# A change to a kernel

A Trainium2 kernel in Tile for eight cores. Each change is traced through the code before it is run; then its result is given, and at the end why.

## The inputs

From the reference program:

~~~python
D_MODEL = 1024
BATCH = 1
SEQ = 512
DEPTH = 2
N_MIXERS = 2
D_FF = ((8 * D_MODEL // 3 + 127) // 128) * 128
HALF_STEP = 0.5
RMS_EPS = 1e-6
MASK_VALUE = -1e30
NSA_HEAD_DIM = 64
NSA_HEADS = D_MODEL // NSA_HEAD_DIM
NSA_KV_HEADS = NSA_HEADS // 4
NSA_GROUP = NSA_HEADS // NSA_KV_HEADS
CMP_BLOCK = 32
CMP_STRIDE = 16
CMP_HIDDEN = NSA_HEAD_DIM
SEL_BLOCK = 64
N_SELECT = 16
WINDOW = 512
Q_BLOCK = 32
FORCED_SCORE = 1e4
NSA_IN = NSA_HEADS * NSA_HEAD_DIM + 6 * NSA_KV_HEADS * NSA_HEAD_DIM + 3 * NSA_HEADS
RWKV_HEAD_DIM = 64
RWKV_HEADS = D_MODEL // RWKV_HEAD_DIM
DECAY_LORA = max(32, int(round(1.8 * D_MODEL ** 0.5 / 32)) * 32)
AAA_LORA = max(32, int(round(1.8 * D_MODEL ** 0.5 / 32)) * 32)
GATE_LORA = max(32, int(round(0.6 * D_MODEL ** 0.8 / 32)) * 32)
GN_EPS = 64e-5
RWKV_IN = 3 * D_MODEL + DECAY_LORA + AAA_LORA + GATE_LORA
kernel_name = 'hybrid_nsa_rwkv7_macaron_sandwich'
_first_inputs = setup_float32
_narrow_inputs = setup_float32
~~~

The reference program's inputs, by name, type and shape, before any split over the cores:

~~~text
x: bfloat16 [1, 512, 1024]
ffn1_norm_pre: bfloat16 [2, 1024]
ffn1_w_gu: bfloat16 [2, 1024, 5632]
ffn1_w_down: bfloat16 [2, 2816, 1024]
ffn1_norm_post: bfloat16 [2, 1024]
mix_norm_pre: bfloat16 [2, 1024]
nsa_w_in: bfloat16 [1, 1024, 2608]
nsa_pe_k: bfloat16 [1, 32, 64]
nsa_w_ck1: bfloat16 [1, 32, 64, 64]
nsa_w_ck2: bfloat16 [1, 64, 64]
nsa_pe_v: bfloat16 [1, 32, 64]
nsa_w_cv1: bfloat16 [1, 32, 64, 64]
nsa_w_cv2: bfloat16 [1, 64, 64]
nsa_w_out: bfloat16 [1, 1024, 1024]
rwkv_mu: bfloat16 [1, 6, 1024]
rwkv_w_in: bfloat16 [1, 1024, 3360]
rwkv_w0: bfloat16 [1, 1024]
rwkv_w_w2: bfloat16 [1, 64, 1024]
rwkv_a0: bfloat16 [1, 1024]
rwkv_w_a2: bfloat16 [1, 64, 1024]
rwkv_w_g2: bfloat16 [1, 160, 1024]
rwkv_k_k: bfloat16 [1, 1024]
rwkv_k_a: bfloat16 [1, 1024]
rwkv_r_k: bfloat16 [1, 16, 64]
rwkv_gn_w: bfloat16 [1, 1024]
rwkv_gn_b: bfloat16 [1, 1024]
rwkv_w_out: bfloat16 [1, 1024, 1024]
mix_norm_post: bfloat16 [2, 1024]
ffn2_norm_pre: bfloat16 [2, 1024]
ffn2_w_gu: bfloat16 [2, 1024, 5632]
ffn2_w_down: bfloat16 [2, 2816, 1024]
ffn2_norm_post: bfloat16 [2, 1024]
~~~

## The kernel

This version passes the check below. Parts that the changes do not touch are left out, as marked.

~~~python
import math
import ml_dtypes
import numpy as np
import concourse.bass as bass
import concourse.tile as tile
from concourse import mybir
ACT = mybir.ActivationFunctionType
ALU = mybir.AluOpType
AX = mybir.AxisListType
BF = mybir.dt.bfloat16
F32 = mybir.dt.float32
NEG = -1e30
S = 512
HT = 128
NCH = S // HT
J = HT // 8
NP = HT // 128
FS = 352
MT = [(0, 128), (128, 128), (256, 96)]
# ... lines 20 to 22 left out
def input_shard_spec():
    eight = ("core_a", "core_b", "hbm")
    return {
# ... lines 26 to 34 left out
        "rwkv_gn_b": (None, eight),
        "rwkv_r_k": (None, eight, None),
        "rwkv_w_w2": (None, None, eight),
# ... lines 38 to 43 stand in the diff
    eye = np.eye(128, dtype=np.float32)
    head = np.kron(np.eye(2), np.ones((64, 64)))
    i = np.arange(128)
# ... lines 47 to 61 left out
    parts = [
# ... lines 63 to 65 left out
        ("m_su", both(low.T)), ("m_iu", both(low.T + np.eye(64))), ("eye64", both(np.eye(64))),
# ... lines 67 to 73 left out
    big = _bf(np.concatenate([a for _, a in parts], 1))
    first = _bf(np.concatenate([eye, np.ones((128, 128)) / 1024.0], 1))
# ... lines 76 to 87 left out
    for c in range(8):
        for h in range(2):
            s = np.float32(2.0 ** (-8.0 * (2 * c + h + 1) / 16))
            rest = s
            for j in range(3):
                b = np.float32(_bf(rest))
# ... lines 94 to 112 stand in the diff
    big_d = nc.inline_tensor(big_np, name="c_big")
    first_d = nc.inline_tensor(first_np, name="c_first")
    kaug_d = nc.inline_tensor(kaug_np, name="c_kaug")
# ... lines 116 to 119 left out
    V, A, T = nc.vector, nc.scalar, nc.tensor
    from contextlib import ExitStack
    with ExitStack() as es:
        pool = es.enter_context(tc.sbuf_pool(name="keep", bufs=1))
        work = es.enter_context(tc.sbuf_pool(name="work", bufs=2))
        psum = es.enter_context(tc.psum_pool(name="psum", bufs=1))
        def keep(name, shape, dt=BF):
            return pool.tile(shape, dt, name=name)
        def wk(tag, shape, dt=BF, bufs=2):
            return work.tile(shape, dt, name=tag, tag=tag, bufs=bufs)
        def ps(shape, dt=F32):
            return psum.tile(shape, dt, name="ps", tag="ps", bufs=6)
        def px(shape, dt=F32):
# ... lines 133 to 138 stand in the diff
        xa = [wr2[:].rearrange("p k f -> p (k f)")[:, 1024 * t:1024 * t + 1024] for t in range(4)]
        for t in range(4):
            ld(out=xa[t], in_=ins["x"][0, 128 * t:128 * t + 128, :])
        first = keep("first", [128, 256])
        grow = keep("grow", [12, 1024])
        nc.scalar.dma_start(out=first[:], in_=first_d[:, :])
        GI = {}
        gains = ["ffn1_norm_pre", "ffn1_norm_post", "mix_norm_pre", "mix_norm_post", "ffn2_norm_pre", "ffn2_norm_post"]
        for n, k in enumerate(gains):
# ... lines 148 to 151 left out
        queue = []
        gates = []
        def paced(inst):
            if gates:
                tc.add_manual_dep(inst.ins, gates[-1].name,
                                  mybir.DependencyInfo(mybir.DependencyClass.Sync, mybir.DependencyReason.DATA),
                                  reason="paced load")
        def load_gu(l, w, half):
            if half == 0:
                wgu[l, w] = pool.tile([128, 8, 2 * FS], BF, name=f"wgu{l}{w}", tag=f"wgu{w}", bufs=1)
            src = ins[f"ffn{w}_w_gu"][l]
            paced(ld(out=wgu[l, w][:, :, half * FS:(half + 1) * FS],
                     in_=src[:, bass.ds(pid * FS + half * 2816, FS)].rearrange("(k p) f -> p k f", p=128)))
        def load_dn(l, w):
            wdn[l, w] = pool.tile([128, 3, 1024], BF, name=f"wdn{l}{w}", tag=f"wdn{w}", bufs=1)
# ... lines 167 to 169 left out
        def queue_ffn(l, w):
            queue.append(lambda: load_gu(l, w, 0))
            queue.append(lambda: load_gu(l, w, 1))
            queue.append(lambda: load_dn(l, w))
# ... lines 174 to 178 left out
        for c in range(NCH):
            ld(out=xs[J * c:J * c + J, :], in_=ins["x"][0, bass.ds(pid * J + c * HT, J), :])
# ... lines 181 to 185 left out
        ident = first[:, 0:128]
        mean1024 = first[:, 128:256]
# ... lines 188 to 192 left out
        for j, base in enumerate([1536, 2048, 1024, 1280, 1792, 2304]):
# ... lines 194 to 211 left out
        qaug = [keep(f"qaug{c}", [73, 2, HT]) for c in range(NCH)]
        for c in range(NCH):
            ld(out=qaug[c][64:73, :, :],
               in_=qrows_d[bass.ds(pid * 9, 9), :].rearrange("r (h q) -> r h q", h=2))
        wno = keep("wno", [128, 1024])
        ld(out=wno[:], in_=ins["nsa_w_out"][0])
        queue_ffn(0, 2)
# ... lines 219 to 222 left out
        wg2 = keep("wg2", [128, 2, 128])
        rrow = keep("rrow", [7, 128])
        RI = {}
        for n, k in enumerate(["rwkv_w0", "rwkv_a0", "rwkv_k_k", "rwkv_k_a", "rwkv_gn_w", "rwkv_gn_b", "rwkv_r_k"]):
            RI[k] = n
        wro = keep("wro", [128, 1024])
# ... lines 229 to 238 left out
        def load_rest():
            paced(ld(out=wl2[0:64, :], in_=ins["rwkv_w_w2"][0]))
            paced(ld(out=wl2[64:128, :], in_=ins["rwkv_w_a2"][0]))
# ... lines 242 to 251 stand in the diff
        NSEM = 2 * NCH * 6
        cc = es.enter_context(tc.collective(
            replica_groups=GR, shared_outs=[t[:] for t in agb + a2d], sems=NSEM))
# ... lines 255 to 258 left out
        def bc_tok(g):
            return g.unsqueeze(2).to_broadcast([128, 8, J])
        def v3(t):
            return t.rearrange("p (d j) -> p d j", j=J)
        gt = keep("gt", [128, 8, 18], F32)
        pg = px([128, 8, 2], BF)
# ... lines 265 to 267 left out
        hres = [None] * NCH
        uc = keep("uc", [128, 8, S + 1])
        def first_norm(t):
            sq = wk("x_sq", [128, 1024], BF, bufs=1)
            ss = wk("x_ss", [128, 1], F32, bufs=4)
            A.activation(sq[:], xa[t], ACT.Square, accum_out=ss[:])
            A.activation(ss[:], ss[:], ACT.Ln, bias=RMS_EPS, scale=1.0 / 1024)
# ... lines 275 to 280 stand in the diff
                ks = slice(4 * half, 4 * half + 4)
                for d in range(4 * half, 4 * half + 4):
# ... lines 283 to 288 stand in the diff
                T.transpose(pt[:, d, :], xs[:, 128 * d:128 * d + 128], ident[0:64, 0:64])
            for c in range(NCH):
                h = wk(f"h{c}", [128, HT], F32)
                V.tensor_copy(v3(h[:]), pt[:, :, J * c:J * c + J])
                hres[c] = h
            pgr = px([128, 8, 12], BF)
# ... lines 295 to 301 left out
        ghalf = keep("ghalf", [128, 8, 4], F32)
        def gain(k, l):
            if k.startswith("ffn") and k.endswith("post"):
# ... lines 305 to 313 stand in the diff
            ln = wk("ln" + tag, [128, J], F32)
            A.activation(ln[:], pm[:], ACT.Ln, bias=RMS_EPS)
            rs = wk("rs" + tag, [128, J], F32)
            A.activation(rs[:], ln[:], ACT.Exp, scale=-0.5)
            return rs[:].unsqueeze(1).to_broadcast([128, 8, J])
# ... lines 319 to 327 stand in the diff
        def a2a_send(c, src):
            sem = next_sem()
            inc = cc.remote_dma_broadcast_einops(a2d[c][:], src[:], remote_sem=sem, rearrange="R p S f -> S p R f")
            cc.wait_inc(sem, inc, acquire=[a2d[c][:]])
        def reduce_and_norm(c, gpost):
            acc = px([128, HT])
            for r in range(8):
# ... lines 335 to 343 stand in the diff
            V.tensor_tensor(h[:], t[:], hres[c][:], op=ALU.add)
            hres[c] = h
        def final_send(c):
            hb = wk(f"hb{c}", [128, HT], BF, bufs=1)
            G = HT // 128
# ... lines 349 to 369 stand in the diff
            if evac_i[0] % 2:
                if scale is None:
                    A.copy(o, i)
                else:
                    A.mul(o, i, scale)
            else:
                if scale is None:
                    V.tensor_copy(o, i)
                else:
                    V.tensor_scalar(o, i, scale, None, op0=ALU.mult)
        def project_out(c, pieces):
# ... lines 381 to 405 stand in the diff
                V.tensor_scalar(e[:sz], e[:sz], 1e18, None, op0=ALU.min)
                q = wk("ffl", [128, HT], F32, bufs=3)
                A.activation(q[:sz], e[:sz], ACT.Ln, bias=1.0)
                s = wk("ffs", [128, HT], BF, bufs=3)
                A.activation(s[:sz], q[:sz], ACT.Exp, scale=-1.0)
# ... lines 411 to 418 stand in the diff
        vsel = [keep(f"vsel{b}", [128, 4, 65]) for b in range(2)]
        ngate = keep("gates", [128, 4, 6], F32)
        pbias = keep("pbias", [128, 2], F32)
        validf = keep("validf", [128, 2], F32)
        def nsa_prepare():
            for c in range(NCH):
                nc.gpsimd.memset(vcmps[c][:, 64:65], 1.0)
            for b in range(2):
                nc.gpsimd.memset(vsel[b][:, :, 64:65], 1.0)
            V.tensor_copy(validf[:], con("valid"))
            pp = px([128, 32], BF)
            T.transpose(pp[:], per[:], ident[0:32, 0:32])
            pet = keep("pet", [128, 32])
            V.tensor_copy(pet[:], pp[:])
            pb = px([128, 1])
            for i in range(32):
                T.matmul(pb[:], wck[:, i, :], pet[:, i:i + 1], start=i == 0, stop=i == 31)
            V.tensor_copy(pbias[:, 0:1], pb[:])
            V.tensor_scalar(pbias[:, 1:2], pb[:], -1.0, None, op0=ALU.mult)
        def nsa(c):
            q = qaug[c]
            lo = c * HT
            def proj(col, dst):
                for k in range(8):
                    T.matmul(dst, wn[:, k, col:col + 128], uview(c, k), start=k == 0, stop=k == 7)
            pq = ps([128, HT])
            proj(0, pq[:])
            A.mul(q[0:64, 0, :], pq[0:64, :], 0.125)
            V.tensor_scalar(q[0:64, 1, :], pq[64:128, :], 0.125, None, op0=ALU.mult)
            pk = ps([128, HT])
            proj(128, pk[:])
            A.copy(kaug[1][0:64, lo:lo + HT], pk[0:64, :])
            V.tensor_copy(kaug[2][0:64, lo:lo + HT], pk[64:128, :])
# ... lines 452 to 457 stand in the diff
            for k in range(8):
                T.matmul(pv[:], uc[:, k, 1 + lo:1 + lo + HT], wn[:, k, 384:518], start=k == 0, stop=k == 7)
            evac(vsel[0][:, c, 0:64], pv[:, 0:64])
            evac(vsel[1][:, c, 0:64], pv[:, 64:128])
            ge = wk("ge", [128, 6], F32)
# ... lines 463 to 468 stand in the diff
            ph = ps([128, 16])
            for i in range(32):
                st = 16 * n0 + i
                T.matmul(ph[:, 0:nn], wck[:, i, :], kcvc[:, st:st + 16 * (nn - 1) + 1:16], start=i == 0, stop=i == 31)
            ce = wk("ce", [128, 16], F32)
            A.activation(ce[:, 0:nn], ph[:, 0:nn], ACT.Exp, scale=-1.0, bias=pbias[:, 1:2])
# ... lines 475 to 486 stand in the diff
            for h in range(2):
                T.matmul(p0[:, h, 0:n1], q[:, h, :], kaug[0][:, 0:n1], start=True, stop=False)
                T.matmul(p0[:, h, 0:n1], ident, con("mc")[:, 32 * c:32 * c + n1], start=False, stop=True)
            V.tensor_reduce(nm[:, :, 0:1], p0[:, :, 0:n1], AX.X, ALU.max, negate=True)
            per = max(1, 2 * (256 // nk)) if nk <= 256 else 1
            hb = [(h, b) for h in range(2) for b in (1, 2)]
            for g in range(0, 4, per):
                p1 = ps([128, per, nk])
                for i, (h, b) in enumerate(hb[g:g + per]):
                    T.matmul(p1[:, i, :], q[:, h, :], kaug[b][:, 0:nk], start=True, stop=False)
                    T.matmul(p1[:, i, nk - 128:nk], ident, con("tri_qk"), start=False, stop=True)
                if per == 4:
                    V.tensor_reduce(nm[:, :, 1:3], p1[:].rearrange("p (h b) k -> p h b k", h=2), AX.X, ALU.max, negate=True)
# ... lines 500 to 509 stand in the diff
                     con("mct")[0:32, lo:lo + HT].unsqueeze(1).to_broadcast([32, 2, HT]), start=False, stop=True)
            pcb = wk("pcb", [32, 2, HT])
            A.activation(pcb[0:n1], pc0[0:n1], ACT.Exp)
            prob = []
            for kb in range(c + 1):
                p2 = ps([128, 2, 2, HT])
                for b in (1, 2):
                    T.matmul(p2[:, b - 1], kaug[b][:, 128 * kb:128 * kb + 128], q[:], start=True, stop=kb < c)
                    if kb == c:
                        T.matmul(p2[:, b - 1], ident, con("tri_kq").unsqueeze(1).to_broadcast([128, 2, 128]),
                                 start=False, stop=True)
# ... lines 521 to 526 stand in the diff
                for b in range(2):
                    for kb in range(c + 1):
                        T.matmul(po[:, h, 1 + b, :], prob[kb][:, b, h, :], vsel[b][:, kb, :], start=kb == 0, stop=kb == c)
# ... lines 530 to 533 left out
                V.tensor_tensor(sc[:, :, 0], sc[:, :, 0], validf[:], op=ALU.mult)
            og = wk("og", [128, 2, 3, 64])
            V.tensor_tensor(og[:], po[:, :, :, 0:64], sc[:].unsqueeze(3).to_broadcast([128, 2, 3, 64]), op=ALU.mult)
# ... lines 537 to 547 stand in the diff
            pg2 = px([128, 8, 18], BF)
            nc.gpsimd.memset(uc[:, :, 0:1], 0.0)
            for d in range(8):
                T.transpose(pg2[:, d, 0:6], mu[:, 128 * d:128 * d + 128], ident[0:6, 0:6])
            V.tensor_copy(gt[:, :, 12:18], pg2[:, :, 0:6])
            cols = [(0, 128, 0), (128, 128, 1), (256, 128, 2), (384, 64, 3), (448, 64, 4), (512, 160, 5)]
            mub = keep("mub", [128, 8, 6])
# ... lines 555 to 563 stand in the diff
            V.tensor_copy(rv[:, 0:7], pr[:])
            V.tensor_scalar(rv[:, 7:8], rv[:, 0:1], -1.0, None, op0=ALU.mult)
            V.tensor_scalar(rv[:, 8:9], rv[:, 1:2], -1.0, None, op0=ALU.mult)
            V.tensor_scalar(rv[:, 9:10], rv[:, 3:4], -1.0, 1.0, op0=ALU.mult, op1=ALU.add)
            s32 = wk("s32", [128, 64], F32)
            sb = wk("sb", [128, 64], BF, bufs=6)
            nc.gpsimd.memset(s32[:], 0.0)
            nc.gpsimd.memset(sb[:], 0.0)
            Sst[0] = (s32, sb)
        def rwkv(c):
            lo = c * HT
# ... lines 575 to 580 stand in the diff
                    T.matmul(dst, wr2[:, k, o:o + w], uc[:, k, lo:lo + HT], start=False, stop=k == 7)
            def f32(n, bufs=2):
                return wk("rw_" + n, [128, HT], F32, bufs=bufs)
            def b16(n, bufs=2):
                return wk("rw_" + n, [128, HT], BF, bufs=bufs)
            def sigmoid(dst, src, e, l, scale=1.0, bias=None, mul=1.0, rows=slice(0, 128)):
                if bias is None:
# ... lines 588 to 593 left out
            pwa = ps([128, HT])
            proj(384, 128, pwa[:])
            e0, l0 = f32("e", 2), f32("l", 2)
            th = b16("th")
            sigmoid(th[0:64], pwa[0:64, :], e0, l0, scale=2.0, mul=2.0, rows=slice(0, 64))
            V.tensor_scalar(th[0:64], th[0:64], -1.0, None, op0=ALU.add)
            V.tensor_copy(th[64:128], pwa[64:128, :])
            pkk = ps([128, HT])
            proj(128, 128, pkk[:])
            k32 = f32("k32")
# ... lines 604 to 609 stand in the diff
            V.tensor_scalar(ssm[:], pss[:], 1e-24, None, op0=ALU.max)
            A.activation(ssm[:], ssm[:], ACT.Ln, scale=float(2 ** 20))
            rn = f32("rn")
            A.activation(rn[:], ssm[:], ACT.Exp, scale=-0.5, bias=10 * LN2)
            pw = ps([128, HT])
            T.matmul(pw[:], wl2[0:64, :], th[0:64], start=True, stop=True)
            pa = ps([128, HT])
            T.matmul(pa[:], wl2[64:128, :], th[64:128], start=True, stop=True)
            lw = f32("lw")
            e1, l1 = f32("e", 2), f32("l", 2)
            sigmoid(lw[:], pw[:], e1, l1, bias=rv[:, 7:8], mul=math.exp(-0.5))
# ... lines 621 to 634 stand in the diff
            proj(640, 32, pg2[:])
            gh = wk("rw_gh", [128, 2, HT], BF, bufs=2)
            e3, l3 = f32("e", 2), f32("l", 2)
# ... lines 638 to 648 stand in the diff
            V.tensor_scalar(km[:], a32[:], col("rwkv_k_a"), rv[:, 9:10], op0=ALU.mult, op1=ALU.add)
            V.tensor_tensor(km[:], km[:], k32[:], op=ALU.mult)
            cum = f32("cum")
            V.tensor_tensor_scan(cum[:], con("scan"), lw[:], 0.0, op0=ALU.mult, op1=ALU.add)
# ... lines 653 to 659 left out
            aT, bT, kT, rT = b16("aT"), b16("bT"), b16("kT"), b16("rT")
            V.tensor_tensor(aT[:], kk[:], pm[:], op=ALU.mult)
            ka = f32("e", 2)
            V.tensor_tensor(ka[:], kk[:], a32[:], op=ALU.mult)
            V.tensor_tensor(bT[:], ka[:], Pi[:], op=ALU.mult)
            V.tensor_tensor(kT[:], km[:], Pi[:], op=ALU.mult)
# ... lines 666 to 671 stand in the diff
            V.tensor_tensor(bon[:], pbn[:], vT[:], op=ALU.mult)
            ptk = ps([128, NP, 4, 128], BF)
            for pr in range(NP):
                for j, x in enumerate((aT, bT, kT, vT)):
                    T.transpose(ptk[:, pr, j, :], x[:, 128 * pr:128 * pr + 128], ident)
# ... lines 677 to 682 stand in the diff
                return x[hs(h), 128 * pr + 64 * p:128 * pr + 64 * p + 64]
            def outer(x, y):
                banks = [ps([128, NP, 64]) for _ in range(2)]
                for pr, p, h in combos:
                    T.matmul(banks[h][hs(p), pr, :], chan(x, pr, p, h), chan(y, pr, p, h), start=True, stop=True)
                return banks
# ... lines 689 to 692 left out
            def masked(banks, n, mask):
                o = wk("rw_" + n, [128, NP, 2, 64])
                for h in range(2):
                    V.tensor_tensor(o[:, :, h, :], banks[h][:], con(mask).unsqueeze(1).to_broadcast([128, NP, 64]), op=ALU.mult)
                return o
            def by_parity():
                return [ps([128, NP, 64]) for _ in range(2)]
            def pview(t):
                return t[:].rearrange("q (r p t) -> q r p t", r=NP, p=2)
            def prod(x, y, width=64):
                pmat = ps([128, NP, 2, width])
                for pr, p, h in combos:
                    T.matmul(pmat[hs(p), pr, h, :], x[hs(p), pr, h, :], y[hs(p), pr, h, :], start=True, stop=True)
                return pmat
            def mat(n, pmat, eng):
                o = wk("rw_" + n, [128, NP, 2, 64])
                if eng == "a":
                    A.copy(m4(o), m4(pmat))
                else:
                    V.tensor_copy(m4(o), m4(pmat))
                return o
            def plus(n, pmat, z):
                o = wk("rw_" + n, [128, NP, 2, 64])
                V.tensor_tensor(m4(o), m4(pmat), m4(z), op=ALU.add)
                return o
            pT = outer(aT, bT)
            Td = masked(pT, "Td", "m_td")
            To = masked(pT, "To", "m_to")
# ... lines 721 to 753 stand in the diff
            rp = b16("rp")
            for p in range(2):
                V.tensor_tensor(pview(rp)[:, :, p, :], prp[p][:], pview(rT)[:, :, p, :], op=ALU.add)
            pnt = by_parity()
            for pr, p, h in combos:
                T.matmul(pnt[p][hs(h), pr, :], Rn[hs(p), pr, h, 0:64], tok[hs(p), pr, 1, hs(h)], start=True, stop=True)
            G = b16("G")
            for p in range(2):
                A.copy(pview(G)[:, :, p, :], pnt[p][:])
            phh = by_parity()
            for pr, p, h in combos:
                T.matmul(phh[p][hs(h), pr, :], tok[hs(p), pr, 2, hs(h)], tok[hs(p), pr, 3, hs(h)], start=True, stop=False)
                T.matmul(phh[p][hs(h), pr, :], tok[hs(p), pr, 1, hs(h)], Rn[hs(p), pr, h, 64:128], start=False, stop=True)
# ... lines 767 to 772 stand in the diff
                pl = P[:, 64 * n + 63:64 * n + 64]
                states.append(sb)
                x = wk("rw_x", [128, 64], F32)
                V.scalar_tensor_tensor(x[:], s32[:], pl, HP[:, 64 * n:64 * n + 64], op0=ALU.mult, op1=ALU.add)
                pst = ps([128, 64])
                for h in range(2):
                    T.matmul(pst[hs(h), :], G[hs(h), 64 * n:64 * n + 64], sb[hs(h), :], start=True, stop=True)
                nb = wk("sb", [128, 64], BF, bufs=6)
                V.scalar_tensor_tensor(nb[:], pst[:], pl, x[:], op0=ALU.mult, op1=ALU.add)
# ... lines 782 to 805 stand in the diff
            A.activation(lv[:], pvr[:], ACT.Ln, bias=GN_EPS)
            A.activation(lv[:], lv[:], ACT.Exp, scale=-0.5)
            V.tensor_tensor(lv[:], lv[:], yc[:], op=ALU.mult)
# ... lines 809 to 847 stand in the diff
~~~

## The check

Each version is built for the chip and then run in the instruction-level simulator with its race detector on. The run must end, and the outputs must be finite and agree with the reference within bounds. A version can fail by a data race, a semaphore race, a deadlock, NaN or inf, wrong values, a read of memory that it has not written, or a refusal by the build. The simulator fills memory that was never written with NaN and refuses most reads of bytes that still belong to an earlier tile. Tile gives a tile its slot at its first write; tiles of one tag take their slots in the order in which the code first writes them, while other ready work may be reordered; a deadlock over slots is found when the kernel is built.

## Change 1, to the kernel above

~~~diff
--- before.py
+++ after.py
@@ -38,6 +38,7 @@
         "rwkv_w_a2": (None, None, eight),
         "rwkv_w_g2": (None, None, eight),
     }
+LIMIT = [2, 2, 2, 2, 2, 2]
 def _bf(a):
     return np.ascontiguousarray(np.asarray(a, np.float32).astype(ml_dtypes.bfloat16))
 def _constants():
@@ -94,19 +95,6 @@
                 qrows[c, 3 + 2 * j: 5 + 2 * j, h] = b
                 rest = np.float32(rest - b)
     return big, off, first, kaug, _bf(qrows.reshape(72, 2 * HT))
-def plan():
-    work = [4.9, 6.5, 4.9, 4.9, 11.0, 4.9]
-    latency = [7.5, 16.0, 7.5, 7.5, 22.0, 7.5]
-    start, norm, out = {}, {}, []
-    for n in range(6):
-        for c in range(NCH):
-            t = start[n, c - 1] + work[n] if c else (start[n - 1, NCH - 1] + 0.5 * work[n - 1] if n else 0.0)
-            if n:
-                t = max(t, norm[n - 1, c] + 2.0)
-            start[n, c] = t
-            norm[n, c] = t + latency[n] + 6.0
-            out.append((n, c, t, t + latency[n], norm[n, c]))
-    return out
 def kernel(tc: tile.TileContext, ins: dict, outs: list) -> None:
     nc = tc.nc
     big_np, off, first_np, kaug_np, qrows_np = _constants()
@@ -133,6 +121,9 @@
             return psum.tile(shape, dt, name="px", tag="px", bufs=2)
         A.preload_act_table_set("natural_log_exp_and_others")
         ld = nc.sync.dma_start
+        tasks, clock, srcs, ready_flags, done_states = [], [0.0], {}, set(), []
+        def add_task(gen, ready, prio, done):
+            tasks.append([ready, prio, gen, done])
         xs = keep("xs", [64, 1024])
         RW = 3 * 128 + 288
         wr2 = keep("wr2", [128, 8, RW])
@@ -242,10 +233,9 @@
             paced(ld(out=wg2[:, 0, :], in_=ins["rwkv_w_g2"][0, 0:128, :]))
             paced(ld(out=wg2[0:32, 1, :], in_=ins["rwkv_w_g2"][0, 128:160, :]))
             paced(ld(out=wro[:], in_=ins["rwkv_w_out"][0]))
-            rwkv_prepare()
+            add_task(rwkv_prepare(), 20.0, (0, 0), lambda: ready_flags.add("rwkv"))
+        queue_ffn(1, 1)
         queue += [load_rkv, load_lora, load_rest]
-        queue_ffn(1, 1)
-        queue += [None] * 3
         queue_ffn(1, 2)
         agb = [keep(f"agb{c}", [128, 8, 8 * J]) for c in range(NCH)]
         a2d = [keep(f"a2d{c}", [128, 8, 8 * J]) for c in range(NCH)]
@@ -275,6 +265,7 @@
             A.activation(ss[:], ss[:], ACT.Exp, scale=-0.5)
             dg = wk("x_d", [128, 128], BF)
             V.tensor_scalar(dg[:], ident, ss[:], None, op0=ALU.mult)
+            yield 0.0, 0.8
             g = gt[:, :, GI["ffn1_norm_pre", 0]]
             for half in range(2):
                 pu = ps([128, 4, 128])
@@ -283,6 +274,7 @@
                     T.matmul(pu[:, d % 4, :], xa[t][:, 128 * d:128 * d + 128], dg[:], start=True, stop=True)
                 V.tensor_tensor(uc[:, ks, 1 + 128 * t:129 + 128 * t], pu[:],
                                 g[:, ks].unsqueeze(2).to_broadcast([128, 4, 128]), op=ALU.mult)
+            yield 1.2, 0.5
         def own_x():
             pt = px([128, 8, 64], BF)
             for d in range(8):
@@ -305,9 +297,7 @@
                 w = 0 if k.startswith("ffn1") else 1
                 return ghalf[:, :, 2 * w + l]
             return gt[:, :, GI[k, l]]
-        def rstd_of(x, tag):
-            sq = wk("sq" + tag, [128, HT], BF, bufs=1)
-            A.activation(sq[:], x, ACT.Square)
+        def rstd_of(sq, tag):
             pm = px([128, J])
             for d in range(8):
                 T.matmul(pm[:], mean1024, sq[:, J * d:J * d + J], start=d == 0, stop=d == 7)
@@ -319,9 +309,13 @@
         def prenorm_send(c, g):
             hg = wk(f"hg{c}", [128, HT], F32, bufs=1)
             V.tensor_tensor(v3(hg[:]), v3(hres[c][:]), bc_tok(g), op=ALU.mult)
-            rs = rstd_of(hres[c][:], f"b{c}")
+            sq = wk(f"sqb{c}", [128, HT], BF, bufs=1)
+            A.activation(sq[:], hres[c][:], ACT.Square)
+            yield 0.2, 1.6
+            rs = rstd_of(sq, f"b{c}")
             u = wk(f"u{c}", [128, HT])
             V.tensor_tensor(v3(u[:]), v3(hg[:]), rs, op=ALU.mult)
+            yield 0.2, 0.9
             sem = next_sem()
             inc = cc.remote_dma_broadcast_einops(agb[c][:], u[:], remote_sem=sem, repeat="R p f -> S p R f")
             cc.wait_inc(sem, inc, acquire=[agb[c][:]])
@@ -335,9 +329,12 @@
                 mm = T.matmul(acc[:], ident, a2d[c][:, r, :], start=r == 0, stop=r == 7)
                 if r == 0:
                     gates.append(mm.ins)
+            sq = wk(f"sqa{c}", [128, HT], BF, bufs=1)
+            A.activation(sq[:], acc[:], ACT.Square)
             sg = wk(f"sg{c}", [128, HT], F32, bufs=1)
             V.tensor_tensor(v3(sg[:]), v3(acc[:]), bc_tok(gpost), op=ALU.mult)
-            rs = rstd_of(acc[:], f"a{c}")
+            yield 0.55, 0.5
+            rs = rstd_of(sq, f"a{c}")
             t = wk(f"hg{c}", [128, HT], F32, bufs=1)
             V.tensor_tensor(v3(t[:]), v3(sg[:]), rs, op=ALU.mult)
             h = wk(f"h{c}", [128, HT], F32)
@@ -349,21 +346,22 @@
             for g in range(G):
                 V.tensor_copy(hb[:, 128 * g:128 * g + 128].rearrange("p (j q) -> p q j", j=J),
                               hres[c][:].rearrange("p (q g j) -> p g q j", g=G, j=J)[:, g])
+            yield 0.0, 1.6
             pf = px([128, HT], BF)
             for g in range(G):
                 T.transpose(pf[:, 128 * g:128 * g + 128], hb[:, 128 * g:128 * g + 128], ident)
             fo = wk(f"fo{c}", [128, HT], BF, bufs=1)
             V.tensor_copy(fo[:], pf[:])
+            yield 0.1, 0.4
             sem = next_sem()
             inc = cc.remote_dma_broadcast_einops(agb[c][:], fo[:], remote_sem=sem, repeat="R p f -> S p R f")
             cc.wait_inc(sem, inc, acquire=[agb[c][:]])
             dst = out[0, HT * c:HT * (c + 1), :].rearrange("(r j) (q e) -> (j q) r e", j=J, e=128 * G)
             nc.sync.dma_start(out=dst, in_=agb[c][:])
-        def uview(c, k):
-            if first_layer[0]:
+        def uview(c, k, first=False):
+            if first:
                 return uc[:, k, 1 + HT * c:1 + HT * (c + 1)]
             return agb[c][:, :, J * k:J * k + J]
-        first_layer = [True]
         evac_i = [0]
         def evac(o, i, scale=None):
             evac_i[0] += 1
@@ -381,25 +379,27 @@
             src = wk(f"a2s{c}", [128, 8, HT], BF, bufs=1)
             sv = src[:].rearrange("p s (d j) -> p d s j", j=J)
             nb = 512 // HT
-            for pr in range(8 // nb):
-                p = ps([128, nb, HT])
-                for i in range(nb):
-                    d = nb * pr + i
-                    for n, (lhs, rhs) in enumerate(pieces(d)):
-                        T.matmul(p[:, i, :], lhs, rhs, start=n == 0, stop=n == len(pieces(d)) - 1)
-                step = 256 // HT
-                for i in range(0, nb, step):
-                    evac(sv[:, nb * pr + i:nb * pr + i + step],
-                         p[:, i:i + step, :].rearrange("p i (s j) -> p i s j", j=J))
+            ws = [pieces(d) for d in range(8)]
+            banks = [ps([128, nb, HT]) for _ in range(8 // nb)]
+            order = [range(len(ws[0]) - 1), [len(ws[0]) - 1]] if len(ws[0]) > 1 else [[0]]
+            for part in order:
+                for d in range(8):
+                    for n in part:
+                        T.matmul(banks[d // nb][:, d % nb, :], ws[d][n][0], ws[d][n][1], start=n == 0 and d % nb == 0,
+                                 stop=n == len(ws[0]) - 1 and d % nb == nb - 1)
+                    if part[-1] == len(ws[0]) - 1 and d % nb == nb - 1:
+                        for i in range(0, nb, 2):
+                            evac(sv[:, d - nb + 1 + i:d - nb + 3 + i],
+                                 banks[d // nb][:, i:i + 2, :].rearrange("p i (s j) -> p i s j", j=J))
             return src
         def ffn(l, w, c):
             W, D = wgu[l, w], wdn[l, w]
-            hT = wk("hT", [128, 3, HT])
+            hT = wk("hT", [128, 3, HT], BF, bufs=4)
             for m, (o, sz) in enumerate(MT):
                 p = ps([128, 2, HT])
                 for half in range(2):
                     for k in range(8):
-                        T.matmul(p[:sz, half, :], W[:, k, half * FS + o:half * FS + o + sz], uview(c, k),
+                        T.matmul(p[:sz, half, :], W[:, k, half * FS + o:half * FS + o + sz], uview(c, k, l == 0 and w == 1),
                                  start=k == 0, stop=k == 7)
                 e = wk("ffe", [128, HT], BF, bufs=3)
                 A.activation(e[:sz], p[:sz, 0, :], ACT.Exp, scale=-1.0)
@@ -411,8 +411,10 @@
                 g = wk("ffg", [128, HT], BF, bufs=3)
                 V.tensor_tensor(g[:sz], p[:sz, 0, :], s[:sz], op=ALU.mult)
                 V.tensor_tensor(hT[:sz, m, :], p[:sz, 1, :], g[:sz], op=ALU.mult)
-            return project_out(c, lambda d: [(D[:sz, m, 128 * d:128 * d + 128], hT[:sz, m, :])
-                                             for m, (o, sz) in enumerate(MT)])
+                yield 1.06, 0.0 if m < 2 else 0.5
+            srcs[c] = project_out(c, lambda d: [(D[:sz, m, 128 * d:128 * d + 128], hT[:sz, m, :])
+                                                for m, (o, sz) in enumerate(MT)])
+            yield 1.8, 0.9
         kcvc = keep("kcvc", [128, S])
         hid = keep("hid", [128, 32])
         vcmps = [keep(f"vcmp{c}", [32, 65]) for c in range(NCH)]
@@ -452,6 +454,7 @@
             pc = ps([128, HT])
             proj(256, pc[:])
             evac(kcvc[:, lo:lo + HT], pc[:])
+            yield 1.6, 0.0
             V.tensor_copy(uc[:, :, 1 + lo:1 + lo + HT].rearrange("p k (r j) -> p k r j", j=J),
                           agb[c][:].rearrange("p r (k j) -> p k r j", j=J))
             pv = ps([128, 134])
@@ -463,6 +466,7 @@
             A.activation(ge[:], pv[:, 128:134], ACT.Exp, scale=-1.0)
             V.tensor_scalar(ge[:], ge[:], 1.0, None, op0=ALU.add)
             V.reciprocal(ngate[:, c, :], ge[:])
+            yield 0.6, 0.0
             vcmp = vcmps[c]
             n0, n1 = max(8 * c - 1, 0), 8 * c + 7
             nn = n1 - n0
@@ -475,12 +479,14 @@
             V.tensor_scalar(ce[:, 0:nn], ce[:, 0:nn], 1.0, None, op0=ALU.add)
             V.reciprocal(ce[:, 0:nn], ce[:, 0:nn])
             V.scalar_tensor_tensor(hid[:, n0:n1], ph[:, 0:nn], pbias[:, 0:1], ce[:, 0:nn], op0=ALU.add, op1=ALU.mult)
+            yield 0.9, 1.3
             pkc = ps([64, 16])
             T.matmul(pkc[:, 0:nn], wc2[0:64, :], hid[0:64, n0:n1], start=True, stop=True)
             V.tensor_copy(kaug[0][0:64, n0:n1], pkc[:, 0:nn])
             pvc = ps([32, 64])
             T.matmul(pvc[0:n1, :], hid[64:128, 0:n1], wc2[64:128, :], start=True, stop=True)
             V.tensor_copy(vcmp[0:n1, 0:64], pvc[0:n1, :])
+            yield 0.3, 0.4
             nm = wk("nm", [128, 2, 3])
             nk = HT * (c + 1)
             p0 = ps([128, 2, 32])
@@ -500,10 +506,12 @@
                 else:
                     h, b = hb[g]
                     V.tensor_reduce(nm[:, h, b:b + per], p1[:], AX.X, ALU.max, negate=True)
+            yield 0.2 + 4 * (0.07 + 0.0005 * nk), 0.4 + min(1.0, 0.0015 * nk)
             pn = ps([3, 2, HT], BF)
             for h in range(2):
                 T.transpose(pn[:, h, :], nm[:, h, :], ident)
             V.tensor_copy(q[64:67, :, :], pn[:])
+            yield 0.15, 0.4
             pc0 = ps([32, 2, HT])
             T.matmul(pc0[0:n1], kaug[0][:, 0:n1], q[:], start=True, stop=False)
             T.matmul(pc0[0:n1], ident[0:32, 0:n1],
@@ -521,6 +529,7 @@
                 pr = wk(f"pr{kb}", [128, 2, 2, HT])
                 A.activation(pr[:], p2[:], ACT.Exp)
                 prob.append(pr)
+            yield 0.3 + 0.27 * (c + 1), 0.8
             po = ps([128, 2, 3, 65])
             for h in range(2):
                 T.matmul(po[:, h, 0, :], pcb[0:n1, h, :], vcmp[0:n1, :], start=True, stop=True)
@@ -537,11 +546,14 @@
             o1 = wk("o1", [128, 2, 64])
             V.tensor_tensor(o1[:], og[:, :, 0, :], og[:, :, 1, :], op=ALU.add)
             V.tensor_tensor(o1[:], o1[:], og[:, :, 2, :], op=ALU.add)
+            yield 0.1 + 0.14 * (c + 1), 1.9
             pt2 = ps([128, 128], BF)
             T.transpose(pt2[:], o1[:].rearrange("p h d -> p (h d)"), ident)
             oT = wk("oT", [128, HT])
             V.tensor_copy(oT[:], pt2[:])
-            return project_out(c, lambda d: [(wno[:, 128 * d:128 * d + 128], oT[:])])
+            yield 0.1, 0.4
+            srcs[c] = project_out(c, lambda d: [(wno[:, 128 * d:128 * d + 128], oT[:])])
+            yield 0.6, 0.9
         rv = keep("rv", [128, 10], F32)
         Sst = {}
         def rwkv_prepare():
@@ -555,9 +567,11 @@
             V.tensor_copy(mub[:], pg2[:, :, 0:6])
             for o, w, j in cols:
                 for k in range(0, 8, 4):
+                    yield 0.0, 1.5
                     V.tensor_tensor(wr2[:, k:k + 4, o:o + w], wr[:, k:k + 4, o:o + w],
                                     mub[:, k:k + 4, j:j + 1].to_broadcast([128, 4, w]), op=ALU.mult)
             for k in range(8):
+                yield 0.0, 1.5
                 V.tensor_tensor(wr[:, k, :], wr[:, k, :], wr2[:, k, :], op=ALU.subtract)
             pr = px([128, 7], BF)
             T.transpose(pr[:], rrow[:], ident[0:7, 0:7])
@@ -575,6 +589,7 @@
             col = lambda k: rv[:, RI[k]:RI[k] + 1]
             V.tensor_copy(uc[:, :, 1 + lo:1 + lo + HT].rearrange("p k (r j) -> p k r j", j=J),
                           agb[c][:].rearrange("p r (k j) -> p k r j", j=J))
+            yield 0.0, 0.4
             def proj(o, w, dst):
                 for k in range(8):
                     T.matmul(dst, wr[:, k, o:o + w], uc[:, k, 1 + lo:1 + lo + HT], start=k == 0, stop=False)
@@ -604,6 +619,16 @@
             A.copy(k32[:], pkk[:])
             ksq = b16("ksq")
             A.activation(ksq[:], pkk[:], ACT.Square, scale=col("rwkv_k_k"))
+            yield 2.1, 0.0
+            prr = ps([128, HT])
+            proj(0, 128, prr[:])
+            r32 = f32("r32")
+            A.copy(r32[:], prr[:])
+            pv = ps([128, HT])
+            proj(256, 128, pv[:])
+            vT = b16("vT")
+            V.tensor_copy(vT[:], pv[:])
+            yield 2.1, 0.0
             pss = ps([128, HT])
             T.matmul(pss[:], con("bones"), ksq[:], start=True, stop=True)
             ssm = f32("ssm")
@@ -621,14 +646,7 @@
             a32 = f32("a32")
             e2, l2 = f32("e", 2), f32("l", 2)
             sigmoid(a32[:], pa[:], e2, l2, bias=rv[:, 8:9])
-            prr = ps([128, HT])
-            proj(0, 128, prr[:])
-            r32 = f32("r32")
-            A.copy(r32[:], prr[:])
-            pv = ps([128, HT])
-            proj(256, 128, pv[:])
-            vT = b16("vT")
-            V.tensor_copy(vT[:], pv[:])
+            yield 0.3, 0.0
             pg1 = ps([128, HT])
             proj(512, 128, pg1[:])
             pg2 = ps([32, HT])
@@ -638,11 +656,7 @@
             sigmoid(gh[:, 0, :], pg1[:], e3, l3)
             e4, l4 = f32("e", 2), f32("l", 2)
             sigmoid(gh[0:32, 1, :], pg2[:], e4, l4, rows=slice(0, 32))
-            pgg = ps([128, HT])
-            T.matmul(pgg[:], wg2[:, 0, :], gh[:, 0, :], start=True, stop=False)
-            T.matmul(pgg[:], wg2[0:32, 1, :], gh[0:32, 1, :], start=False, stop=True)
-            gg = b16("gg")
-            A.copy(gg[:], pgg[:])
+            yield 2.1, 0.0
             kk = f32("kk")
             V.scalar_tensor_tensor(kk[:], k32[:], col("rwkv_k_k"), rn[:], op0=ALU.mult, op1=ALU.mult)
             km = f32("km")
@@ -666,6 +680,12 @@
             V.tensor_tensor(rT[:], r32[:], P[:], op=ALU.mult)
             rkk = b16("rkk")
             V.scalar_tensor_tensor(rkk[:], r32[:], col("rwkv_r_k"), km[:], op0=ALU.mult, op1=ALU.mult)
+            yield 0.0, 3.0
+            pgg = ps([128, HT])
+            T.matmul(pgg[:], wg2[:, 0, :], gh[:, 0, :], start=True, stop=False)
+            T.matmul(pgg[:], wg2[0:32, 1, :], gh[0:32, 1, :], start=False, stop=True)
+            gg = b16("gg")
+            A.copy(gg[:], pgg[:])
             pbn = ps([128, HT])
             T.matmul(pbn[:], con("bones"), rkk[:], start=True, stop=True)
             bon = f32("bon")
@@ -677,6 +697,7 @@
             tok = wk("rw_tok", [128, NP, 4, 128])
             A.copy(tok[:, :, 0:2], ptk[:, :, 0:2])
             V.tensor_copy(tok[:, :, 2:4], ptk[:, :, 2:4])
+            yield 0.6, 0.0
             combos = [(pr, p, h) for pr in range(NP) for p in range(2) for h in range(2)]
             hs = lambda h: slice(64 * h, 64 * h + 64)
             def chan(x, pr, p, h):
@@ -721,33 +742,42 @@
             TdT = masked(outer(bT, aT), "TdT", "m_tdt")
             Z1 = wk("rw_Z1", [128, NP, 2, 64])
             V.tensor_tensor(m4(Z1), mb("eye64"), m4(TdT), op=ALU.subtract)
+            yield 0.4, 0.9
             T2 = mat("T2", prod(TdT, Td), "a")
-            T2T = mat("T2T", prod(Td, TdT), "a")
+            T2T = mat("T2T", prod(Td, TdT), "v")
+            MTm = masked(outer(kT, aT), "MT", "m_su")
+            yield 0.5, 0.5
             Z2 = plus("Z2", prod(T2, Z1), Z1)
             T4 = mat("T4", prod(T2T, T2), "a")
-            T4T = mat("T4T", prod(T2, T2T), "a")
+            T4T = mat("T4T", prod(T2, T2T), "v")
+            BTm = masked(outer(bT, rT), "BT", "m_iu")
+            yield 0.6, 0.5
+            T8 = mat("T8", prod(T4T, T4), "a")
             Z3 = plus("Z3", prod(T4, Z2), Z2)
-            T8 = mat("T8", prod(T4T, T4), "a")
+            KTm = masked(outer(kT, rT), "KT", "m_iu")
+            yield 0.5, 0.5
             Z4 = plus("Z4", prod(T8, Z3), Z3)
-            MTm = masked(outer(kT, aT), "MT", "m_su")
-            BTm = masked(outer(bT, rT), "BT", "m_iu")
-            KTm = masked(outer(kT, rT), "KT", "m_iu")
+            yield 0.2, 0.4
             E = mat("E", prod(Z4, To), "a")
-            ET = mat("ET", prod(To, Z4), "a")
-            E2T = mat("E2T", prod(E, ET), "a")
+            ET = mat("ET", prod(To, Z4), "v")
             R = wk("rw_R", [128, NP, 2, 128])
             pmv = ps([128, NP, 2, 64])
             for pr, p, h in combos:
                 T.matmul(pmv[hs(p), pr, h, :], MTm[hs(p), pr, h, :], tok[hs(p), pr, 3, hs(h)], start=True, stop=True)
             for pr in range(NP):
-                nc.gpsimd.tensor_copy(R[:, pr, :, 0:64], tok[:, pr, 0, :].rearrange("p (h d) -> p h d", h=2))
+                V.tensor_copy(R[:, pr, :, 0:64], tok[:, pr, 0, :].rearrange("p (h d) -> p h d", h=2))
             A.copy(R[:, :, :, 64:128].rearrange("p a b c -> p (a b) c"), m4(pmv))
+            yield 0.5, 0.5
+            E2T = mat("E2T", prod(E, ET), "v")
             R1 = wk("rw_R1", [128, NP, 2, 128])
             A.copy(m4(R1), m4(prod(Z4, R, 128)))
+            yield 0.5, 0.5
             R2 = wk("rw_R2", [128, NP, 2, 128])
             V.tensor_tensor(m4(R2), m4(prod(E2T, R1, 128)), m4(R1), op=ALU.add)
+            yield 0.25, 0.45
             Rn = wk("rw_Rn", [128, NP, 2, 128])
             V.tensor_tensor(m4(Rn), m4(prod(ET, R2, 128)), m4(R2), op=ALU.subtract)
+            yield 0.25, 0.45
             prp = by_parity()
             for pr, p, h in combos:
                 T.matmul(prp[p][hs(h), pr, :], Rn[hs(p), pr, h, 0:64], BTm[hs(p), pr, h, :], start=True, stop=True)
@@ -767,6 +797,16 @@
             HP = f32("ssm")
             for n in range(2 * NP):
                 V.tensor_scalar(HP[:, 64 * n:64 * n + 64], phh[n % 2][:, n // 2, :], P[:, 64 * n + 63:64 * n + 64], None, op0=ALU.mult)
+            py = by_parity()
+            for pr, p, h in combos:
+                T.matmul(py[p][hs(h), pr, :], tok[hs(p), pr, 3, hs(h)], KTm[hs(p), pr, h, :], start=True, stop=False)
+                T.matmul(py[p][hs(h), pr, :], Rn[hs(p), pr, h, 64:128], BTm[hs(p), pr, h, :], start=False, stop=True)
+            y0 = f32("a32")
+            for p in range(2):
+                A.copy(pview(y0)[:, :, p, :], py[p][:])
+            yield 0.8, 0.6
+            while len(done_states) < c:
+                yield 0.0, 0.5
             s32, sb = Sst[0]
             states = []
             for n in range(2 * NP):
@@ -782,24 +822,22 @@
                 ns = wk("s32", [128, 64], F32)
                 V.scalar_tensor_tensor(ns[:], pst[:], pl, x[:], op0=ALU.mult, op1=ALU.add)
                 s32, sb = ns, nb
+                yield 0.1, 0.5
             Sst[0] = (s32, sb)
-            py, py2 = by_parity(), ps([128, HT])
-            for pr, p, h in combos:
-                T.matmul(py[p][hs(h), pr, :], tok[hs(p), pr, 3, hs(h)], KTm[hs(p), pr, h, :], start=True, stop=False)
-                T.matmul(py[p][hs(h), pr, :], Rn[hs(p), pr, h, 64:128], BTm[hs(p), pr, h, :], start=False, stop=True)
-            y0 = f32("a32")
-            for p in range(2):
-                A.copy(pview(y0)[:, :, p, :], py[p][:])
+            done_states.append(c)
+            py2 = ps([128, HT])
             for pr, p, h in combos:
                 T.matmul(chan(py2, pr, p, h), states[2 * pr + p][hs(h), :], chan(rp, pr, p, h), start=True, stop=True)
             yb = b16("yb")
             V.tensor_tensor(yb[:], py2[:], y0[:], op=ALU.add)
+            yield 0.2, 0.4
             pmn = ps([128, HT])
             T.matmul(pmn[:], con("bmean"), yb[:], start=True, stop=True)
             yc = b16("yc")
             V.tensor_tensor(yc[:], yb[:], pmn[:], op=ALU.subtract)
             ysq = b16("ysq")
             A.activation(ysq[:], yc[:], ACT.Square)
+            yield 0.1, 0.7
             pvr = ps([128, HT])
             T.matmul(pvr[:], con("bmean"), ysq[:], start=True, stop=True)
             lv = f32("rn")
@@ -809,39 +847,70 @@
             V.scalar_tensor_tensor(lv[:], lv[:], col("rwkv_gn_w"), bon[:], op0=ALU.mult, op1=ALU.add)
             z = b16("z")
             V.scalar_tensor_tensor(z[:], lv[:], col("rwkv_gn_b"), gg[:], op0=ALU.add, op1=ALU.mult)
-            return project_out(c, lambda d: [(wro[:, 128 * d:128 * d + 128], z[:])])
-        for t in range(4):
-            first_norm(t)
+            yield 0.1, 1.7
+            srcs[c] = project_out(c, lambda d: [(wro[:, 128 * d:128 * d + 128], z[:])])
+            yield 0.6, 0.9
         steps = []
         for l in range(2):
             steps.append((lambda c, l=l: ffn(l, 1, c), ("ffn1_norm_post", l), ("mix_norm_pre", l)))
             steps.append((nsa if l == 0 else rwkv, ("mix_norm_post", l), ("ffn2_norm_pre", l)))
             steps.append((lambda c, l=l: ffn(l, 2, c), ("ffn2_norm_post", l),
                           ("ffn1_norm_pre", 1) if l == 0 else None))
-        events = []
-        for n, c, t_fn, t_send, t_norm in plan():
-            events += [(t_fn, 0, n, c), (t_send, 1, n, c), (t_norm, 2, n, c)]
-        srcs = {}
-        for _, kind, n, c in sorted(events):
-            fn, gp, gn = steps[n]
-            if kind == 0:
-                first_layer[0] = n == 0
-                if c == 0:
-                    if n == 1:
-                        nsa_prepare()
-                srcs[n, c] = fn(c)
-                if n == 0 and c == 0:
+        def compute(n, c):
+            if n == 0:
+                yield from first_norm(c)
+                if c == 1:
                     own_x()
-            elif kind == 1:
-                a2a_send(c, srcs.pop((n, c)))
+            pop_loads(max(0, len(queue) - [12, 12, 9, 6, 3, 0][n]))
+            if n == 1 and c == 0:
+                nsa_prepare()
+                yield 1.0, 0.0
+            if n == 4:
+                while "rwkv" not in ready_flags:
+                    yield 0.0, 0.5
+            yield from steps[n][0](c)
+        def norms(n, c):
+            _, gp, gn = steps[n]
+            yield from reduce_and_norm(c, gain(*gp))
+            if gn is None:
+                yield from final_send(c)
             else:
-                with tc.high_priority():
-                    reduce_and_norm(c, gain(*gp))
-                    if gn is None:
-                        final_send(c)
-                    else:
-                        prenorm_send(c, gain(*gn))
-                if queue:
-                    load = queue.pop(0)
-                    if load is not None:
-                        load()
+                yield from prenorm_send(c, gain(*gn))
+        def after_norm(n, c):
+            if len(queue) > 3 or (queue and n >= 2 and c >= NCH - 2 or n > 2):
+                pop_loads(1)
+            if n < 5:
+                waiting[n + 1].append((c, clock[0] + 2.0))
+                admit(n + 1)
+        def pop_loads(count):
+            for _ in range(min(count, len(queue))):
+                queue.pop(0)()
+        def after_compute(n, c):
+            a2a_send(c, srcs.pop(c))
+            add_task(norms(n, c), clock[0] + 2.0, (-1, n, c), lambda: after_norm(n, c))
+            running[n] -= 1
+            admit(n)
+        def admit(n):
+            while waiting[n] and running[n] < LIMIT[n]:
+                c, ready = waiting[n].pop(0)
+                running[n] += 1
+                add_task(compute(n, c), ready, (n, c, 0), lambda c=c: after_compute(n, c))
+        waiting = [[] for _ in range(6)]
+        running = [0] * 6
+        with tc.manual_schedule(engines={mybir.EngineType.PE, mybir.EngineType.Activation, mybir.EngineType.DVE,
+                                         mybir.EngineType.Pool}):
+            waiting[0] = [(c, 0.0) for c in range(NCH)]
+            admit(0)
+            while tasks:
+                now = [x for x in tasks if x[0] <= clock[0]]
+                if not now:
+                    clock[0] = min(x[0] for x in tasks)
+                    continue
+                x = min(now, key=lambda x: x[1])
+                try:
+                    w, lat = next(x[2])
+                    clock[0] += w
+                    x[0] = clock[0] + lat
+                except StopIteration:
+                    tasks.remove(x)
+                    x[3]()
~~~

### Trace

1. Hunks in order.
 - `LIMIT` is added and `plan()` goes.
 - A task list, clock and flag sets are added.
 - `load_rest` now queues `rwkv_prepare()` as a task. The queue order becomes ffn(0,2), ffn(1,1), three rwkv loads, ffn(1,2).
 - `first_norm`, `prenorm_send`, `reduce_and_norm`, `final_send`, `ffn`, `nsa`, `rwkv_prepare` and `rwkv` become generators. `rstd_of` takes a ready square.
 - `uview` takes a `first` argument. `project_out` holds two PSUM banks and sets start once per bank. `hT` gets bufs=4.
 - In `rwkv`, `prr`/`pv`, `pgg`, the mask products, `E2T` and `py` move. Some evacuations go from ACT to DVE, and the R copy from Pool to DVE.
 - The driver becomes a cooperative loop inside `tc.manual_schedule`.

2. `project_out`, FFN: `len(ws[0])` is 3, so `order` is `[range(2), [2]]`. A bank is `[128, 4, 128]` fp32, which is 2048 bytes, exactly one.
 - d=0, n=0 has start true and clears the bits of the whole bank on all four quadrants (M is 128). n=1 then adds.
 - d=1, n=0 has start false and writes columns 128 to 255, whose bits are clear. Does it add to stale data? The Trainium skill's PSUM page states that a matmul without `first_mm` overwrites where the bit is clear, and allows groups on disjoint columns to share one start. So it overwrites.
 - d=4 starts bank 1 likewise. In the last part n=2 adds everywhere; d=3 and d=7 carry stop, and each bank's evacuation follows its last matmul. The sums are right.

3. The single-piece case (nsa, rwkv) has `order` `[[0]]`. Start falls at d=0 and d=4, stop at d=3 and d=7, and the other d overwrite clear bits. `evac` slices are `sv[:, d-3+i : d-1+i]`: 0:2 and 2:4, then 4:6 and 6:8. All eight destinations are covered. Two engines reading one bank are serialized by the same-bank dependency.

4. Slots under a fixed order: does a tile's first write precede a later read of the tile it must displace? `ps` has six and `px` two. `acc` is read by `Square` and by `sg` before `yield 0.55, 0.5`; `pm`, `pf`, `pt`, `pgr`, `pp` and `pb` finish within their step. In `rwkv_prepare`, `pg2` is read into `gt` and `mub` before the first loop yield. Every `ps` tile (`p`, `pv`, `p0`, `po`, `pkk`, `prr`, `pa`, `pg1`, `phh`, `py`) is evacuated before the next yield. No PSUM slot crosses a yield.

5. Work tags with bufs=2 now serve two live chunks, as `running[n] < LIMIT[n]` admits two.
 - `dg`, `nm`, `pcb`, `pr{kb}`, `o1`, `oT`, `th`, `k32`, `r32`, `vT`, `gh`, `tok`, `Rn` each have one live tile per chunk.
 - Reused tags: `a32` then `y0`. `a32` is last read by `ka`, before `y0`; `y0` lives to `yb`. So a chunk holds one at a time. `ssm` is dead after `rn`, then `HP` takes the tag. `rn` is dead after `kk`, then `lv`.
 - `e` and `l` live within a step. A third chunk enters only from `after_compute`, when the first has emitted its last read.
 - `hT` has four slots. Lines 653 to 659, which make `P` and its companions, are left out and stay open.

6. The state chain: chunk c spins at `while len(done_states) < c`. Chunk c-1 appends only after writing `Sst[0]`, so c reads the right state. `py2` follows the append with no yield; `states` needs the entry `sb` and one `nb`, and `sb` has six slots.

7. Could c+1 overtake c in `nsa`, reading `hid`, `kaug` or `vsel` before c writes them? Chunk c is admitted first and has smaller priority `(n, c, 0)`. The latencies are equal or grow with c (`0.0015 * nk`), so c reaches each step earlier and wins ties. In step 4 for c=1, `hid[0:64, 0:15]` needs c=0's step-3 columns 0 to 6, already emitted.

8. `rwkv` polls `"rwkv" not in ready_flags` with `yield 0.0, 0.5`, while the step after the uc copy waits 0.4. Could c=1 leave the poll first and read `uc[:, k, 128:256]`, whose column 128 is chunk 0's, before chunk 0's copy? When the clock jumps by 0.5 or more (`0.55` in a norm, `1.06` in ffn), both polls fall due and run at one clock value, c=0 first, and both then add the same 0.5. From then on they stay in phase. Such steps of n=3 chunks 2 and 3 should follow c=1's admission. `rwkv_prepare` at priority `(0, 0)` sorts ahead of both, so both see the flag at one pass and c=0 leads. A wrong order would need a phase gap that survives those jumps; it looks unlikely, though the clock is not summed exactly.

9. Loads: the queue has twelve entries by the printed lines. `[12, 12, 9, 6, 3, 0]` means ffn(0,2) is in before n=2, ffn(1,1) before n=3, the rwkv loads before n=4, and ffn(1,2) before n=5. Every `wgu[l, w]` name exists before its read. In `after_norm`, four pops in n=0 make the fourth `load_gu(1,1,0)`, after norm (0,3), when all n=0 reads of tag `wgu1` are emitted. The first pop of ffn(1,2) can come at norm (2,2). If chunk 3's reads of `wgu[0,2]` come later, the DMA on the sync queue waits for that tile's release; the reads wait for nothing behind that DMA. No cycle forms.

10. `own_x` runs in `compute(0, 1)` after its `first_norm`. `norms(0, 0)` reads `hres[0]`. c=1 is admitted together with c=0, and takes its second step and `own_x` during c=0's 0.5 and 0.9 latencies; norms wait a further 2.0. So `hres` is set.

11. `xa` lies in `wr2`. `rwkv_prepare` is added by the ninth pop, around norm (2,0), long after `first_norm(3)`; later writes to `wr2` are ordered behind those reads.

12. Collectives: a2a 24, prenorm 20 and final 4 make 48, which is `NSEM`. All cores run the same Python loop, so semaphores match. A remote write to `agb[c]` for the next stage needs this core's a2a data, which needs its matmuls, and in `rwkv` and `nsa` the uc copy, that read `agb[c]`. `a2d[c]` is guarded symmetrically by the broadcast. `srcs[c]` is popped before the next stage of c.

13. Operands: the DVE `mat` reads one PSUM input and writes SBUF. The R copy is SBUF to SBUF. `pgg` reads `gh` written two steps earlier. `py` reads `KTm`, `BTm` and `Rn`, all emitted. `hT` grows by 2·3·128·2 = 1536 bytes per partition; the total cannot be formed from the printed lines.

14. Weighing: no certain fault stands. The riskiest new access is the start-less matmul into a shared bank, closed by `start=n == 0 and d % nb == 0`, which clears the bank first. Residual risk lies in slot reuse in the unprinted lines and the polling order of step 8. The forecast is a pass.

Verdict before the run: it passes the check (chance of passing: 77 in 100).

### Result

The version passed the check.

## Why change 1 passed

A near version deadlocked:

~~~text
concourse.bass_interp.DeadlockException: Deadlock detected!
Tile hT_2582 (needed by I-2609, InstTensorTensor from kernel.py::413) is waiting for a slot of tag 'hT' (without tag= or offset=, a tile's tag is its name) of pool 'work' (bufs=2); all of that tag's slots are held by hT_2372, hT_2540.
If the tiles on a line above must be live at the same time, raise bufs= for their tag or give some of them another tag.
Core 0, ins I-2624, InstTensorTensor from kernel.py::339 deadlocked waiting for instruction I-2609, InstTensorTensor from kernel.py::413 to start in instruction I-2624
[cut]
~~~

From that version to this one:

~~~diff
--- before.py
+++ after.py
@@ -386,14 +386,14 @@
                 for d in range(8):
                     for n in part:
-                        T.matmul(banks[d // nb][:, d % nb, :], ws[d][n][0], ws[d][n][1], start=n == 0, stop=n == len(ws[0]) - 1)
-                    step = 256 // HT
-                    if part[-1] == len(ws[0]) - 1 and d % step == step - 1:
-                        i = d % nb - step + 1
-                        evac(sv[:, d - step + 1:d + 1],
-                             banks[d // nb][:, i:i + step, :].rearrange("p i (s j) -> p i s j", j=J))
+                        T.matmul(banks[d // nb][:, d % nb, :], ws[d][n][0], ws[d][n][1], start=n == 0 and d % nb == 0,
+                                 stop=n == len(ws[0]) - 1 and d % nb == nb - 1)
+                    if part[-1] == len(ws[0]) - 1 and d % nb == nb - 1:
+                        for i in range(0, nb, 2):
+                            evac(sv[:, d - nb + 1 + i:d - nb + 3 + i],
+                                 banks[d // nb][:, i:i + 2, :].rearrange("p i (s j) -> p i s j", j=J))
             return src
         def ffn(l, w, c):
             W, D = wgu[l, w], wdn[l, w]
-            hT = wk("hT", [128, 3, HT])
+            hT = wk("hT", [128, 3, HT], BF, bufs=4)
             for m, (o, sz) in enumerate(MT):
                 p = ps([128, 2, HT])
~~~

The easiest break was the `hT` tag. `running[n] < LIMIT[n]` caps each stage at two chunks, but stages 2 and 3 are both `ffn`, and `after_norm` calls `admit(n + 1)` while later chunks of stage 2 still run. So up to four `hT` tiles can be live across the `ffn` yields, each from its first write until `project_out`. `hT = wk("hT", [128, 3, HT], BF, bufs=4)` holds them.

The near version kept the default of two. Its message shows hT_2582 waiting at I-2609 with both slots held by hT_2372 and hT_2540, and I-2624, also a tensor_tensor, waiting for I-2609 to start. Under `tc.manual_schedule` the instructions that would free a holder likely stand behind the blocked one. Three live tiles need two stages by the code; that these were 2 and 3 is likely, as the message names no stage. The rule comes from the message and the code.

The same hunk repairs a second fault, not run because the build stopped first. With `start=n == 0`, the starts at d = 1, 2 and 3 would clear d = 0's bits, so its n = 2 piece would overwrite its partial sum. The Trainium skill's PSUM page says a start clears the written-bits, not the data, of the whole bank in the quadrants it writes. `start=n == 0 and d % nb == 0` prevents that.

On a chip. No chip run of this version is shown, and a pass in the simulator leaves that open.

The trace in hindsight. Step 2 closed the bank risk correctly. For `hT`, step 5 gave the right slot count without the reason.

- Step 5, "A third chunk enters only from after_compute": false for `hT`. `after_norm` also admits, into the next stage, so stages 2 and 3 together can have four `ffn` chunks live.
- Step 10, "during c=0's 0.5 and 0.9 latencies": by the loop c=1's second step falls in the first 0.5 at clock 2.0, and `own_x` in the 0.5 after m=2, at clock 6.38, before c=0 resumes at 7.44. The conclusion stands.
- Step 7, "`hid[0:64, 0:15]`": for c=1 the key matmul reads `hid[0:64, n0:n1]`, columns 7 to 14, all its own. The read that needs c=0's columns 0 to 6 is `hid[64:128, 0:n1]` in the `pvc` matmul. The conclusion stands.

Step 8's "unlikely" is a guess, step 7 argues from the model's latencies, and step 5 leaves the tiles of unprinted lines open. The pass settles these doubts for this schedule in the simulator only.

To carry over. When a kernel becomes interleaved tasks under a fixed engine order, count the live tiles of each tag over all stages that share it, not per stage limit. When accumulation groups sharing a PSUM bank in the same quadrants are split into passes, check that only the first matmul there has start.
